# A change to a kernel

A Trainium2 kernel in Tile for eight cores. Each change is traced through the code before it is run; then its result is given, and at the end why.

## The inputs

From the reference program:

~~~python
D_MODEL = 2048
BATCH = 1
SEQ = 512
DEPTH = 1
POOL_WINDOWS = (2, 4, 8, 16)
POOL_GROUPS = 4
POOL_GROUP_DIM = D_MODEL // 16
POOL_WIDTH = POOL_GROUPS * POOL_GROUP_DIM
GDN_HEAD_DIM = 128
GDN_HEADS = (3 * D_MODEL // 8) // GDN_HEAD_DIM
GDN_WIDTH = GDN_HEADS * GDN_HEAD_DIM
GDN_CONV = 4
GDN_CHUNK = 64
LRU_BLOCK_DIM = 128
LRU_WIDTH = D_MODEL - POOL_WIDTH - GDN_WIDTH
LRU_BLOCKS = LRU_WIDTH // LRU_BLOCK_DIM
LRU_CONV = 4
LRU_C = 8.0
IN_SIZES = (POOL_WIDTH, GDN_WIDTH, GDN_WIDTH, GDN_WIDTH, GDN_WIDTH, GDN_HEADS, GDN_HEADS, LRU_WIDTH, LRU_WIDTH)
IN_COLS = POOL_WIDTH + 4 * GDN_WIDTH + 2 * GDN_HEADS + 2 * LRU_WIDTH
D_FF = 3 * D_MODEL
FFN_CONV = 3
EPS = 1e-6
kernel_name = 'hymba_pool_gdn_rglru_convffn'
~~~

The reference program's inputs, by name, type and shape, before any split over the cores:

~~~text
x: bfloat16 [1, 512, 2048]
norm1_w: bfloat16 [1, 2048]
w_in: bfloat16 [1, 2048, 5132]
pool_w: bfloat16 [1, 4, 128, 128]
pool_b: bfloat16 [1, 4, 128]
pool_scale: bfloat16 [1, 512]
gdn_conv_w: bfloat16 [1, 4, 2304]
gdn_a_log: bfloat16 [1, 6]
gdn_dt_bias: bfloat16 [1, 6]
gdn_norm_w: bfloat16 [1, 128]
lru_conv_w: bfloat16 [1, 4, 768]
lru_conv_b: bfloat16 [1, 768]
lru_wa: bfloat16 [1, 6, 128, 128]
lru_ba: bfloat16 [1, 768]
lru_wx: bfloat16 [1, 6, 128, 128]
lru_bx: bfloat16 [1, 768]
lru_lambda: bfloat16 [1, 768]
w_out: bfloat16 [1, 2048, 2048]
norm2_w: bfloat16 [1, 2048]
ffn_up: bfloat16 [1, 2048, 12288]
ffn_conv_w: bfloat16 [1, 3, 6144]
ffn_down: bfloat16 [1, 6144, 2048]
final_norm_w: bfloat16 [2048]
~~~

## The kernel

This version passes the check below. Parts that the changes do not touch are left out, as marked.

~~~python
import numpy as np
import ml_dtypes
from concourse import mybir
import concourse.bass as bass
from concourse.mybir import AluOpType as A, ActivationFunctionType as F
BF = mybir.dt.bfloat16
F32 = mybir.dt.float32
GROUPS = [list(range(8))]
ALL8 = ("core_a", "core_b", "hbm")
LEVELS = (1, 2, 4, 8, 16, 32, 64)
EPS = 1e-6
def input_shard_spec():
    return {
        "x": (None, ALL8, None),
        "w_out": (None, None, ALL8),
        "ffn_down": (None, ALL8, None),
        "ffn_conv_w": (None, None, ALL8),
    }
def const_tables():
# ... lines 20 to 27 stand in the diff
    for b in LEVELS[:-1]:
        masks.append(((q // b) % 2 == 0) & (p // b == q // b + 1))
    cb2 = np.stack(masks, 1).astype(ml_dtypes.bfloat16)
    sel = np.zeros((128, 4, 64))
    for j in range(4):
        for k in range(128):
            sel[k, j, 16 * j + k % 16] = 1
    m16 = np.zeros((128, 64), np.float32)
    for a in range(64):
# ... lines 37 to 46 stand in the diff
            for s in range(max(0, t - w + 1), t + 1):
                band[g, s, 0, t] += 1.0 / min(t + 1, w)
                band[g, s, 1, t] += 1.0 / w
            for s in range(t - w + 1, 0):
# ... lines 51 to 57 stand in the diff
    out = outs[0][0]
    V, S, G, T = nc.vector, nc.scalar, nc.gpsimd, nc.tensor
    dma = nc.sync.dma_start
    tabs = {k: nc.inline_tensor(v, name="tab_" + k) for k, v in const_tables().items()}
    pid = nc.sync.partition_id()
    h6 = pid % 6
    p4 = pid % 4
    win = ins["w_in"][0].rearrange("(k p) f -> p k f", p=128)
    up = ins["ffn_up"][0].rearrange("(k p) f -> p k f", p=128)
    with (
        tc.sbuf_pool(name="keep", bufs=1) as keep,
        tc.psum_pool(name="ps", bufs=1) as pp,
        tc.manual_schedule(engines={mybir.EngineType.Activation, mybir.EngineType.SP}),
    ):
        cnt = [0]
        def bank(i, dtype=F32, shape=None):
            cnt[0] += 1
            if shape is None:
                shape = [128, 512] if dtype == F32 else [128, 1024]
            return pp.tile(shape, dtype, name="bk%d_%d" % (i, cnt[0]), tag="bank%d" % i)
        rot = [0]
        def mm(dtype=F32, shape=None):
# ... lines 80 to 91 stand in the diff
        PT = kt([128, 57], F32, "PT")
        y2_all = kt([128, 8, 2, 512], BF, "y2_all")
        yg_all = kt([128, 8, 512], BF, "yg_all")
        x1_all = [kt([128, 8, 512], BF, "x1_all%d" % m) for m in range(2)]
        ss_all = kt([8, 512], F32, "ss_all")
        xr64 = kt([64, 8, 256], BF, "xr64")
        xo = kt([64, 8, 256], BF, "xo")
# ... lines 99 to 112 stand in the diff
        wb = {n: et([128, 16, 128], BF, "w_" + n) for n in ("q", "k", "v", "xr")}
        cb2 = et([128, 14, 128], BF, "cb2")
        band = et([128, 3, 128], BF, "band")
# ... lines 116 to 133 stand in the diff
        dma(out=prm[27:39, :], in_=ins["gdn_conv_w"][0].rearrange("t (j h c) -> t j h c", j=3, c=128)[:, :, bass.ds(h6, 1), :].rearrange("t j a c -> (t j a) c"))
        dma(out=prm[23:27, :], in_=ins["lru_conv_w"][0][:, bass.ds(c0, 128)])
        for r, nm in ((17, "lru_conv_b"), (18, "lru_ba"), (19, "lru_bx"), (20, "lru_lambda")):
            dma(out=prm[r:r + 1, :], in_=ins[nm][0:1, bass.ds(c0, 128)])
        dma(out=prm[21:22, :], in_=ins["pool_b"][0][bass.ds(p4, 1), :])
        dma(out=prm[22:23, :], in_=ins["pool_scale"][0:1, bass.ds(128 * p4, 128)])
# ... lines 140 to 147 stand in the diff
        dma(out=wawx[:, 0, :], in_=ins["lru_wa"][0][bass.ds(h6, 1)].rearrange("a p c -> (a p) c"))
        dma(out=wawx[:, 1, :], in_=ins["lru_wx"][0][bass.ds(h6, 1)].rearrange("a p c -> (a p) c"))
        dma(out=band[:], in_=tabs["band"][bass.ds(p4, 1)].rearrange("a p b c -> (a p) b c"))
        dma(out=poolw[:], in_=ins["pool_w"][0][bass.ds(p4, 1)].rearrange("a p c -> (a p) c"))
        def load_up(gv, i, t):
            dma(out=t[:], in_=up[:, :, bass.ds(6144 * gv + 256 * i + 768 * pid, 256)])
# ... lines 154 to 164 stand in the diff
            sems=9)
        cc = cc_cm.__enter__()
        sems = iter(cc.sems)
        def bcast(dst, src, **kw):
            s = next(sems)
# ... lines 170 to 201 stand in the diff
        col = lambda i: PT[:, i:i + 1]
        dg = et([128, 16, 128], BF, "dg")
        for t in range(4):
            for j in range(3):
                V.tensor_scalar(dg[:, 4 * j + t, :], ident, col(27 + 3 * t + j), None, A.mult)
            V.tensor_scalar(dg[:, 12 + t, :], ident, col(23 + t), None, A.mult)
# ... lines 208 to 230 stand in the diff
        pg = bank(5)
        T.matmul(pg[:, 0:4], lhsT=tri, rhs=gcol(GG), start=True, stop=True)
        T.matmul(pg[:, 4:8], lhsT=onesf, rhs=gcol(GG), start=True, stop=True)
        V.tensor_copy(gs[:, GC:GC + 2, :], pg[:, 0:8].rearrange("p (a b) -> p a b", a=2))
        V.tensor_tensor(gcol(KDS), gcol(GL), gcol(GC), A.subtract)
        S.activation(gcol(EG), gcol(GC), F.Exp)
        S.activation(gcol(KDS), gcol(KDS), F.Exp)
        S.activation(gcol(EGL), gcol(GL), F.Exp)
        V.tensor_tensor(gcol(KBS), gcol(BE), gcol(EG), A.mult)
        V.tensor_scalar(gcol(VBS), gcol(BE), 0.5, None, A.mult)
        trg = et([128, 4, 128], F32, "trg")
        idb = et([128, 4, 128], F32, "idb")
        egI = et([128, 4, 128], BF, "egI")
        for n in range(4):
            V.tensor_scalar(trg[:, n, :], tri, gs[:, GG, n:n + 1], None, A.mult)
        for n in range(4):
            V.tensor_scalar(idb[:, n, :], identf, gs[:, BE, n:n + 1], None, A.mult)
            G.tensor_scalar(egI[:, n, :], ident, gs[:, EGL, n:n + 1], None, A.mult)
        pgr = bank(6)
        T.matmul(pgr[:], lhsT=onesf, rhs=trg[:].rearrange("p n t -> p (n t)"), start=True, stop=True)
        pbr = bank(7)
        T.matmul(pbr[:], lhsT=onesf, rhs=idb[:].rearrange("p n t -> p (n t)"), start=True, stop=True)
        dua = et([128, 4, 128], F32, "dua")
        dla = et([128, 4, 128], F32, "dla")
        for n in range(4):
            V.tensor_scalar(dua[:, n, :], pgr[:, 128 * n:128 * n + 128], gs[:, GC, n:n + 1], 0.0, A.subtract, A.min)
            V.tensor_scalar(dla[:, n, :], pgr[:, 128 * n:128 * n + 128], gs[:, GC, n:n + 1], 0.0, A.subtract, A.max)
        DU = et([128, 4, 128], BF, "DU")
        DL = et([128, 4, 128], BF, "DL")
        DUb = et([128, 4, 128], BF, "DUb")
        DLb = et([128, 4, 128], BF, "DLb")
        DUi = et([128, 4, 128], BF, "DUi")
        eGr = et([128, 512], BF, "eGr")
        S.activation(DU[:], dua[:], F.Exp)
        S.activation(DL[:], dla[:], F.Exp, scale=-1.0)
        S.activation(eGr[:], pgr[:], F.Exp)
        V.tensor_tensor(DUb[:], DU[:], pbr[:].rearrange("p (n t) -> p n t", n=4), A.mult)
# ... lines 268 to 281 stand in the diff
        V.tensor_tensor(lp[:, 1:2], lp[:, 0:1], col(20), A.max)
        S.activation(lp[:, 2:3], lp[:, 1:2], F.Exp, scale=-1.0)
        S.activation(lp[:, 3:4], lp[:, 2:3], F.Ln, bias=one1)
        V.scalar_tensor_tensor(lp[:, 4:5], lp[:, 0:1], 0.0, lp[:, 3:4], A.max, A.add)
        V.tensor_scalar(lp[:, 5:6], lp[:, 4:5], -4.0, None, A.mult)
        V.tensor_scalar(lp[:, 6:7], lp[:, 4:5], 4.0, None, A.mult)
        hb = et([128, 4], F32, "hb")
# ... lines 289 to 298 stand in the diff
            p = mm()
# ... lines 300 to 336 stand in the diff
            T.matmul(pkk[:, c], lhsT=kT[:, c], rhs=kT[:, c], start=True, stop=True)
# ... lines 338 to 353 stand in the diff
            T.transpose(pkt[:, c], kT[:, c], ident)
        ktok = et([128, 4, 128], BF, "ktok")
        S.activation(ktok[:], pkt[:, 0:512].rearrange("p (n t) -> p n t", n=4), F.Copy)
# ... lines 357 to 384 stand in the diff
            rowst = Rt[:].rearrange("p n (j two b) -> p n j two b", two=2, b=b)
            nj = 64 // b
            py = bank(4, F32)
            pyv = py[:, 0:256].rearrange("p (n j b) -> p n j b", n=4, b=b)
            for n in range(4):
                T.matmul(pyv[:, n], lhsT=LB[b][:, n, :], rhs=rows[:, n, :, 1, :], start=True, stop=True)
            y = et([128, 4, 64], BF, "y%d" % (LEVELS.index(b) % 2))
            S.activation(y[:].rearrange("p n f -> p (n f)"), py[:, 0:256], F.Copy)
            if not last:
                pz = bank(5, F32)
                pzv = pz[:, 0:256].rearrange("p (n j b) -> p n j b", n=4, b=b)
                for n in range(4):
                    T.matmul(pzv[:, n], lhsT=UB[b][:, n, :], rhs=rowst[:, n, :, 0, :], start=True, stop=True)
                z = et([128, 4, 64], BF, "z%d" % (LEVELS.index(b) % 2))
                V.tensor_copy(z[:].rearrange("p n f -> p (n f)"), pz[:, 0:256])
            p1 = bank(6, F32)
            for n in range(4):
                T.matmul(p1[:, 64 * n:64 * n + 64], lhsT=Rt[:, n, :], rhs=y[:, n, :], start=True, stop=True)
            if not last:
                p2 = bank(7, F32)
                for n in range(4):
                    T.matmul(p2[:, 64 * n:64 * n + 64], lhsT=R[:, n, :], rhs=z[:, n, :], start=True, stop=True)
            for n in range(0, 4, 4):
                V.tensor_tensor(rows[:, :, :, 1, :], rows[:, :, :, 1, :],
                                p1[:, 0:256].rearrange("p (n j b) -> p n j b", n=4, b=b), A.subtract)
                if not last:
# ... lines 411 to 421 stand in the diff
        T.matmul(pi[:], lhsT=wawx[:, 1, :], rhs=xc[:], start=True, stop=True)
        tr = et([128, 512], F32, "tr")
        ti = et([128, 512], BF, "ti")
# ... lines 425 to 486 stand in the diff
            T.matmul(pw[n // 2][:, 256 * (n % 2):256 * (n % 2) + 256], lhsT=R[:, n, :], rhs=kv[:, n, :], start=True, stop=True)
        S.activation(wcu[:, 0:2, :], pw[0][:].rearrange("p (n t) -> p n t", n=2), F.Copy)
        V.tensor_copy(wcu[:, 2:4, :], pw[1][:].rearrange("p (n t) -> p n t", n=2))
        wc = lambda n: wcu[:, n, 0:128]
        uc = lambda n: wcu[:, n, 128:256]
        pA = bank(6)
        AT = et([128, 2, 128], BF, "AT")
        for n in (1, 2):
            T.matmul(pA[:, 128 * n - 128:128 * n], lhsT=wc(n), rhs=kd[:, n, :], start=True, stop=True)
        V.tensor_tensor(AT[:], egI[:, 1:3, :], pA[:, 0:256].rearrange("p (n t) -> p n t", n=2), A.subtract)
        st_ps = bank(7)
        SS = et([128, 3, 128], BF, "SS")
        for n in range(3):
            c = slice(128 * n, 128 * n + 128)
# ... lines 501 to 504 left out
        pQ = bank(5)
        for n in range(1, 4):
            T.matmul(pQ[:, 128 * n - 128:128 * n], lhsT=wc(n), rhs=att[:, n, :], start=True, stop=True)
        Qe = et([128, 3, 128], BF, "Qe")
        V.tensor_tensor(Qe[:], qd[:, 128:512].rearrange("p (n t) -> p n t", n=3), pQ[:, 0:384].rearrange("p (n t) -> p n t", n=3), A.subtract)
        po = bank(4)
        for n in range(4):
            c = slice(128 * n, 128 * n + 128)
# ... lines 513 to 528 stand in the diff
        og = et([128, 512], BF, "og")
        V.tensor_tensor(og[:], po[:], gz[:], A.mult)
        pon = bank(6)
        T.matmul(pon[:], lhsT=ones, rhs=osq[:], start=True, stop=True)
        lno = et([128, 512], F32, "lno")
        ro = et([128, 512], BF, "ro")
        S.activation(lno[:], pon[:], F.Ln, scale=1.0 / 128, bias=eps1)
        S.activation(ro[:], lno[:], F.Exp, scale=-0.5)
        yg = et([128, 512], BF, "yg")
        V.tensor_tensor(yg[:], og[:], ro[:], A.mult)
        bcast(yg_all[:], yg[:], repeat="R p f -> S p R f")
        x1s = [et([128, 512], BF, "x1s%d" % m) for m in range(2)]
        x1q = et([128, 2, 512], BF, "x1q")
        order = [("l", j) for j in range(6)] + [("p", j) for j in range(4)]
        po1 = [mm(), mm()]
        for m in range(2):
            mc = slice(128 * m, 128 * m + 128)
            for i, (kind, j) in enumerate(order):
                kk = j if kind == "p" else 10 + j
                T.matmul(po1[m][:], lhsT=wout[:, kk, mc], rhs=y2_all[:, j, 1 if kind == "p" else 0, :], start=(i == 0), stop=False)
            for r in range(8):
                T.matmul(po1[m][:, 64 * r:64 * r + 64], lhsT=xo[:, r, mc], rhs=ident[0:64, 0:64], start=False, stop=False)
        n2col = et([128, 2], F32, "n2col")
        n2r = et([2, 128], BF, "n2r")
        dma(out=n2r[:], in_=ins["norm2_w"][0].rearrange("(k p) -> k p", p=128)[bass.ds(2 * pid, 2), :])
        pn2 = bank(7, BF)
        T.transpose(pn2[:, 0:2], n2r[:], ident[0:2, 0:2])
        V.tensor_copy(n2col[:], pn2[:, 0:2])
        for m in range(2):
            mc = slice(128 * m, 128 * m + 128)
            for j in range(6):
                T.matmul(po1[m][:], lhsT=wout[:, 4 + j, mc], rhs=yg_all[:, j, :], start=False, stop=(j == 5))
            S.activation(x1s[m][:], po1[m][:], F.Copy, scale=n2col[:, m:m + 1])
            bcast(x1_all[m][:], x1s[m][:], repeat="R p f -> S p R f")
            V.tensor_copy(x1T[:, m, :], po1[m][:])
            V.tensor_tensor(x1q[:, m, :], x1T[:, m, :], x1T[:, m, :], A.mult)
        pq = bank(6)
        for m in range(2):
            T.matmul(pq[0:1, :], lhsT=ones[:, 0:1], rhs=x1q[:, m, :], start=(m == 0), stop=(m == 1))
        ssr = et([1, 512], F32, "ssr")
        V.tensor_copy(ssr[:], pq[0:1, :])
        bcast(ss_all[:], ssr[:], repeat="R p f -> S (R p) f")
        cc_cm.__exit__(None, None, None)
        early_cm.__exit__(None, None, None)
        late_cm = tc.sbuf_pool(name="late", bufs=1, reuse_waits="tile")
        late = late_cm.__enter__()
        lt = lambda shape, dtype, name: late.tile(shape, dtype, name=name, tag=name)
        down = lt([128, 6, 2048], BF, "down")
        for gv in range(2):
            for i in (1, 2):
                upw[gv][i] = lt([128, 16, 256], BF, "upw%d_%d" % (gv, i))
        y2f = y2_all[:].rearrange("p r a f -> p (r a f)")
# ... lines 581 to 586 stand in the diff
        dma(out=down[:], in_=ins["ffn_down"][0].rearrange("(k p) f -> p k f", p=128))
        for j in range(4):
            dma(out=fnw[16 * j:16 * j + 16, :], in_=ins["final_norm_w"][512 * j:512 * j + 512].partition_broadcast(16))
        pr2 = bank(7)
        T.matmul(pr2[:], lhsT=onesf[0:8, :], rhs=ss_all[:], start=True, stop=True)
        lr2 = lt([128, 512], F32, "lr2")
        r2 = lt([128, 512], BF, "r2")
        S.activation(lr2[:], pr2[:], F.Ln, scale=1.0 / 2048, bias=eps1)
        S.activation(r2[:], lr2[:], F.Exp, scale=-0.5)
        x1r = lt([128, 4, 256], BF, "x1r")
        px = bank(5, BF)
        for i in range(4):
# ... lines 599 to 604 stand in the diff
            nb[0] = (nb[0] + 1) % 7
            return bank(nb[0])
        for f in range(6):
            pgv = []
            for gv in range(2):
                p = fbank()
                for m in range(2):
                    for r in range(8):
                        T.matmul(p[:], lhsT=upw[gv][f // 2][:, 2 * r + m, 128 * (f % 2):128 * (f % 2) + 128], rhs=x1_all[m][:, r, :],
# ... lines 614 to 618 left out
            w3 = lambda t: col(39 + 6 * t + f)
            cv = lt([128, 512], BF, "cv%d" % (f % 2))
            V.tensor_scalar(cv[:], gp[:, 2:514], w3(2), None, A.mult)
            V.scalar_tensor_tensor(cv[:], gp[:, 1:513], w3(1), cv[:], A.mult, A.add)
            V.scalar_tensor_tensor(cv[:], gp[:, 0:512], w3(0), cv[:], A.mult, A.add)
            gl = lt([128, 512], BF, "gl%d" % (f % 2))
            S.activation(gl[:], cv[:], F.Gelu_apprx_tanh)
            vv = lt([128, 512], BF, "vv%d" % (f % 2))
            V.tensor_tensor(vv[:], pgv[1][:], r2[:], A.mult)
            V.tensor_tensor(act[f][:], vv[:], gl[:], A.mult)
        vpid = nc.vector.partition_id()
# ... lines 630 to 639 stand in the diff
                    if j % 2:
                        S.activation(part[:, 512 * j:512 * j + 512], p[:], F.Copy)
                    else:
                        V.tensor_copy(part[:, 512 * j:512 * j + 512], p[:])
                own = part[:, bass.ds(vpid * 256, 256)]
                V.tensor_tensor(own, own, x1r[:, t, :], A.add)
# ... lines 646 to 658 stand in the diff
                fo = lt([64, 512], BF, "fo%d" % t)
                V.scalar_tensor_tensor(fo[:], pf[0:64, :], fs[:, 2:3], fnw[:], A.mult, A.mult)
                s = next(sems)
                inc = cc.remote_dma_broadcast_einops(e4[t][:], fo[:], remote_sem=s, repeat="R p f -> S p R f")
# ... lines 663 to 666 stand in the diff
~~~

## The check

Each version is built for the chip and then run in the instruction-level simulator with its race detector on. The run must end, and the outputs must be finite and agree with the reference within bounds. A version can fail by a data race, a semaphore race, a deadlock, NaN or inf, wrong values, a read of memory that it has not written, or a refusal by the build. The simulator fills memory that was never written with NaN and refuses most reads of bytes that still belong to an earlier tile. Tile gives a tile its slot at its first write; tiles of one tag take their slots in the order in which the code first writes them, while other ready work may be reordered; a deadlock over slots is found when the kernel is built.

## Change 1, to the kernel above

~~~diff
--- before.py
+++ after.py
@@ -20,8 +20,7 @@
     p = np.arange(128)[:, None]
     q = np.arange(128)[None, :]
     ident = (p == q)
-    cf = np.stack([(p <= q), np.ones((128, 128)), (p % 64 == q % 64), ident], 1).astype(np.float32)
-    cb1 = np.stack([ident, np.ones((128, 128))], 1).astype(ml_dtypes.bfloat16)
+    cb1 = ident.astype(ml_dtypes.bfloat16)
     masks = [(p <= q)]
     for b in LEVELS:
         masks.append(((p // b) % 2 == 0) & (q // b == p // b + 1))
@@ -37,10 +36,13 @@
         for b in range(64):
             if a % 16 == b % 16:
                 m16[a, b] = 1
-    absel = np.zeros((12, 6, 2), np.float32)
+    absel = np.zeros((13, 6, 3), np.float32)
     for h in range(6):
         absel[h, h, 0] = 1
         absel[6 + h, h, 1] = 1
+        absel[12, h, 2] = 1
+    oh12 = np.zeros((13, 128), np.float32)
+    oh12[12] = 1
     band = np.zeros((4, 128, 3, 128))
     for g, w in enumerate((2, 4, 8, 16)):
         for t in range(128):
@@ -51,7 +53,7 @@
                 band[g, 128 + s, 2, t] += 1.0 / w
             band[g, t, 0, t] -= 1
             band[g, t, 1, t] -= 1
-    return dict(cf=cf, cb1=cb1, cb2=cb2, sel=sel.astype(ml_dtypes.bfloat16), m16=m16, absel=absel,
+    return dict(oh12=oh12, cb1=cb1, cb2=cb2, sel=sel.astype(ml_dtypes.bfloat16), m16=m16, absel=absel,
                 band=band.astype(ml_dtypes.bfloat16))
 def kernel(tc, ins, outs):
     nc = tc.nc
@@ -80,12 +82,14 @@
             rot[0] = (rot[0] + 1) % 4
             return bank(rot[0], dtype, shape)
         kt = lambda shape, dtype, name: keep.tile(shape, dtype, name=name, tag=name)
-        cf = kt([128, 4, 128], F32, "cf")
-        cb1 = kt([128, 2, 128], BF, "cb1")
+        ident = kt([128, 128], BF, "ident")[:]
+        ones = kt([128, 128], BF, "ones")[:]
+        onesf = kt([128, 128], F32, "onesf")[:]
         sel = kt([128, 4, 64], BF, "sel")
         m16 = kt([64, 64], F32, "m16")
-        absel = kt([12, 2], F32, "absel")
-        eps_t = kt([128, 4], F32, "eps_t")
+        absel = kt([13, 3], F32, "absel")
+        oh12 = kt([13, 128], F32, "oh12")
+        eps_t = kt([128, 5], F32, "eps_t")
         prm = kt([57, 128], BF, "prm")
         n1r = kt([16, 128], BF, "n1r")
         n1 = kt([128, 16], F32, "n1")
@@ -99,14 +103,13 @@
         wout = kt([128, 16, 256], BF, "wout")
         upw = [[kt([128, 16, 256], BF, "upw%d_%d" % (gv, i)) if i < 1 else None for i in range(3)] for gv in range(2)]
         x1T = kt([128, 2, 512], BF, "x1T")
-        tri, onesf, fold, identf = (cf[:, i, :] for i in range(4))
-        ident, ones = cb1[:, 0, :], cb1[:, 1, :]
         early_cm = tc.sbuf_pool(name="early", bufs=1, reuse_waits="tile")
         early = early_cm.__enter__()
-        shared = {"xt": "P0", "dua": "P0", "lnt_k": "P0", "la": "P0", "ssr": "P0", "sq": "P1", "dla": "P1", "lnt_q": "P1",
-                  "m2": "P1", "xs": "P2", "trg": "P2", "tr": "P2", "ab_all": "P3", "idb": "P3", "nth": "P3",
-                  "lnm": "P4", "lno": "P4", "bi": "P5", "x1q": "P5", "w_q": "W0", "w_pool": "W0", "w_k": "W1", "w_gr": "W1",
-                  "w_v": "W2", "w_z": "W2"}
+        shared = {"xt": "P0", "dua": "P0", "la": "P0", "ssr": "P0", "dla": "P1", "lnt_q": "P1",
+                  "m2": "P1", "sq": "P2", "trg": "P2", "tr": "P2", "idb": "P3", "nth": "P3",
+                  "lnm": "P4", "lno": "P4", "lnt_k": "P4", "bi": "P5", "x1q": "P5", "lrs": "P5",
+                  "w_k": "W0", "w_gr": "W0", "w_q": "W1", "w_z": "W1", "w_v": "W2", "w_pool": "W2",
+                  "sqt_q": "sqt_k", "rk_q": "rk_k", "uT": "s_k", "u": "tq", "dT": "tv", "osq": "tz", "og": "zz", "hh": "ti"}
         et = lambda shape, dtype, name: early.tile(shape, dtype, name=name, tag=shared.get(name, name))
         xt = et([128, 1024], BF, "xt")
         wab = et([128, 16, 12], BF, "wab")
@@ -116,18 +119,19 @@
         poolw = et([128, 128], BF, "poolw")
         wawx = et([128, 2, 128], BF, "wawx")
         alog = et([128, 2], BF, "alog")
-        hTm = [et([128, 8, 64], BF, "hTm%d" % i) for i in range(2)]
+        hTm = [et([128, 4, 2, 64], BF, "hTm%d" % i) for i in range(2)]
         hT = [et([128, 8, 8, 64], BF, "hT%d" % i) for i in range(2)]
-        ab_all = et([12, 8, 64], F32, "ab_all")
+        ab_all = et([13, 8, 64], F32, "ab_all")
         xin = ins["x"][0]
         for h in range(2):
             dma(out=xt[64 * h:64 * h + 64, :], in_=xin[:, 1024 * h:1024 * h + 1024])
+        S.dma_start(out=ident, in_=tabs["cb1"][:, :])
         S.dma_start(out=n1r[:], in_=ins["norm1_w"][0].rearrange("(k p) -> k p", p=128))
-        S.dma_start(out=cb1[:], in_=tabs["cb1"][:, :, :])
-        S.dma_start(out=cf[:], in_=tabs["cf"][:, :, :])
+        S.preload_act_table_set("natural_log_exp_and_others")
         dma(out=wab[:], in_=win[:, :, 3584:3596])
-        dma(out=wb["q"][:], in_=win[:, :, bass.ds(512 + 128 * h6, 128)])
+        dma(out=wb["k"][:], in_=win[:, :, bass.ds(1280 + 128 * h6, 128)])
         dma(out=absel[:], in_=tabs["absel"][:, bass.ds(h6, 1), :].rearrange("p a b -> p (a b)"))
+        dma(out=oh12[:], in_=tabs["oh12"][:, :])
         dma(out=alog[:, 0:1], in_=ins["gdn_a_log"][0:1, bass.ds(h6, 1)].partition_broadcast(128).rearrange("p a b -> p (a b)"))
         dma(out=alog[:, 1:2], in_=ins["gdn_dt_bias"][0:1, bass.ds(h6, 1)].partition_broadcast(128).rearrange("p a b -> p (a b)"))
         c0 = 128 * h6
@@ -140,8 +144,8 @@
         dma(out=prm[0:16, :], in_=ins["norm2_w"][0].rearrange("(k p) -> k p", p=128))
         dma(out=prm[16:17, :], in_=ins["gdn_norm_w"][0:1, :])
         dma(out=prm[39:57, :], in_=ins["ffn_conv_w"][0].rearrange("t (m c) -> (t m) c", c=128))
+        dma(out=wb["q"][:], in_=win[:, :, bass.ds(512 + 128 * h6, 128)])
         dma(out=cb2[:], in_=tabs["cb2"][:, :, :])
-        dma(out=wb["k"][:], in_=win[:, :, bass.ds(1280 + 128 * h6, 128)])
         dma(out=wb["v"][:], in_=win[:, :, bass.ds(2048 + 128 * h6, 128)])
         dma(out=xr64[:], in_=xin.rearrange("r (s f) -> r s f", s=8))
         dma(out=wb["xr"][:], in_=win[:, :, bass.ds(3596 + 128 * h6, 128)])
@@ -154,11 +158,14 @@
         def load_w(name, src):
             wb[name] = et([128, 16, 128], BF, "w_" + name)
             dma(out=wb[name][:], in_=src)
+        G.memset(ones, 1.0)
+        G.memset(onesf, 1.0)
+        V.memset(eps_t[:, 4:5], 4 * EPS)
         V.memset(eps_t[:, 0:1], EPS)
         V.memset(eps_t[:, 1:2], 1.0)
         V.memset(eps_t[:, 2:3], float(np.log(0.5)))
         V.memset(eps_t[:, 3:4], float(np.log(128.0 ** -0.5)))
-        eps1, one1, lnhalf, lnq = (eps_t[:, i:i + 1] for i in range(4))
+        eps1, one1, lnhalf, lnq, eps4 = (eps_t[:, i:i + 1] for i in range(5))
         cc_cm = tc.collective(
             replica_groups=GROUPS,
             shared_outs=[hT[0][:], hT[1][:], ab_all[:], xo[:], y2_all[:], yg_all[:], x1_all[0][:], x1_all[1][:], ss_all[:]],
@@ -170,32 +177,42 @@
             inc = cc.remote_dma_broadcast_einops(dst, src, remote_sem=s, **kw)
             cc.wait_inc(s, inc, acquire=[dst])
         sq = et([128, 1024], BF, "sq")
-        st = et([128, 4], F32, "st")
-        S.activation(sq[:], xt[:], F.Square, accum_out=st[:, 0:1])
-        ps = bank(4)
-        T.matmul(ps[:, 0:1], lhsT=fold, rhs=st[:, 0:1], start=True, stop=True)
-        S.activation(st[:, 1:2], ps[:, 0:1], F.Ln, bias=eps1, scale=1.0 / 2048)
-        S.activation(st[:, 2:3], st[:, 1:2], F.Exp, scale=-0.5)
-        xs = et([128, 1024], BF, "xs")
-        V.tensor_scalar(xs[:], xt[:], st[:, 2:3], None, A.mult)
+        zc = et([128, 13], F32, "zc")
+        fold = et([128, 64], F32, "fold")
+        V.memset(zc[:], 0.0)
+        S.activation(sq[:], xt[:], F.Square, accum_out=zc[:, 12:13])
+        V.tensor_tensor(fold[:], ident[:, 0:64], ident[:, 64:128], A.add)
+        pst = [bank(6, BF), bank(4, BF)]
+        for b in range(8):
+            T.transpose(pst[b // 4][:, 128 * (b % 4):128 * (b % 4) + 128], xt[:, 128 * b:128 * b + 128], ident)
         pn = bank(5, BF)
         T.transpose(pn[:, 0:16], n1r[:], ident[0:16, 0:16])
         V.tensor_copy(n1[:], pn[:, 0:16])
-        pst = bank(6, BF)
-        for b in range(8):
-            T.transpose(pst[:, 128 * b:128 * b + 128], xs[:, 128 * b:128 * b + 128], ident)
-        pv = pst[:].rearrange("p (b h r) -> p b h r", b=8, h=2)
-        for h in range(2):
-            V.tensor_tensor(hTm[h][:], pv[:, :, h, :], n1[:, 8 * h:8 * h + 8].unsqueeze(2).to_broadcast([128, 8, 64]), A.mult)
-        bcast(hT[0][:], hTm[0][:], repeat="R p k f -> S p R k f")
+        n1v = n1[:].rearrange("p (h b) -> p b h", h=2)
+        for i in range(2):
+            V.tensor_tensor(hTm[i][:], pst[i][:, 0:512].rearrange("p (b h r) -> p b h r", b=4, h=2),
+                            n1v[:, 4 * i:4 * i + 4, :].unsqueeze(3).to_broadcast([128, 4, 2, 64]), A.mult)
+        bcast(hT[0][:], hTm[0][:].rearrange("p b h r -> p (b h) r"), repeat="R p k f -> S p R k f")
         psab = bank(7)
+        T.matmul(psab[0:13, 0:64], lhsT=zc[:], rhs=fold[:], start=True, stop=False)
         for k in range(16):
-            T.matmul(psab[0:12, 0:64], lhsT=wab[:, k, :], rhs=hTm[k // 8][:, k % 8, :], start=(k == 0), stop=(k == 15))
-        abm = et([12, 64], F32, "abm")
-        V.tensor_copy(abm[:], psab[0:12, 0:64])
+            T.matmul(psab[0:12, 0:64], lhsT=wab[:, k, :], rhs=hTm[(k % 8) // 4][:, k % 4, k // 8, :], start=False, stop=(k == 15))
+        abm = et([13, 64], F32, "abm")
+        V.tensor_copy(abm[:], psab[0:13, 0:64])
         bcast(ab_all[:], abm[:], repeat="R p f -> S p R f")
-        bcast(hT[1][:], hTm[1][:], repeat="R p k f -> S p R k f")
-        bcast(xo[:], xr64[:], rearrange="R p S f -> S p R f")
+        bcast(hT[1][:], hTm[1][:].rearrange("p b h r -> p (b h) r"), repeat="R p k f -> S p R k f")
+        abf = ab_all[:].rearrange("p r f -> p (r f)")
+        prs = bank(6)
+        T.matmul(prs[:], lhsT=oh12[:], rhs=abf, start=True, stop=True)
+        lrs = et([128, 512], F32, "lrs")
+        rs = et([128, 512], F32, "rs")
+        S.activation(lrs[:], prs[:], F.Ln, scale=1.0 / 2048, bias=eps1)
+        S.activation(rs[:], lrs[:], F.Exp, scale=-0.5)
+        tri = et([128, 128], F32, "tri")
+        identf = et([128, 128], F32, "identf")
+        V.tensor_copy(tri[:], cb2[:, 0, :])
+        V.tensor_copy(identf[:], ident)
+        tri, identf = tri[:], identf[:]
         pprm = bank(5, BF)
         T.transpose(pprm[:, 0:57], prm[:], ident[0:57, 0:57])
         V.tensor_copy(PT[:], pprm[:, 0:57])
@@ -208,23 +225,26 @@
         gs = et([128, 20, 4], F32, "gs")
         gcol = lambda i: gs[:, i, :]
         pab = bank(4)
-        abf = ab_all[:].rearrange("p r f -> p (r f)")
-        pabv = pab[:, 0:8].rearrange("p (n c) -> p n c", c=2)
+        pabv = pab[:, 0:12].rearrange("p (n c) -> p n c", c=3)
         for n in range(4):
             T.matmul(pabv[:, n, :], lhsT=abf[:, 128 * n:128 * n + 128], rhs=absel[:], start=True, stop=True)
         al = et([128, 4], F32, "al")
         V.tensor_copy(al[:, 0:2], alog[:])
         S.activation(al[:, 2:3], al[:, 0:1], F.Exp)
         V.tensor_scalar(al[:, 3:4], al[:, 2:3], -1.0, None, A.mult)
-        XA, XN, AB, E1, L1, SPL, GG, GC, GL, NB, EB, BE, EG, KBS, KDS, EGL, VBS = range(17)
-        V.tensor_scalar(gcol(XA), pabv[:, :, 0], al[:, 1:2], None, A.add)
+        XA, XN, AB, E1, L1, SPL, GG, GC, GL, NB, EB, BE, EG, KBS, KDS, EGL, VBS, RS = range(18)
+        S.activation(gcol(RS), pabv[:, :, 2], F.Ln, scale=1.0 / 2048, bias=eps1)
+        S.activation(gcol(RS), gcol(RS), F.Exp, scale=-0.5)
+        V.tensor_tensor(gcol(XA), pabv[:, :, 0], gcol(RS), A.mult)
+        V.tensor_tensor(gcol(NB), pabv[:, :, 1], gcol(RS), A.mult)
+        V.tensor_scalar(gcol(XA), gcol(XA), al[:, 1:2], None, A.add)
         V.tensor_scalar(gcol(XN), gcol(XA), -1.0, None, A.mult)
         V.tensor_tensor(gcol(AB), gcol(XA), gcol(XN), A.max)
         S.activation(gcol(E1), gcol(AB), F.Exp, scale=-1.0)
         S.activation(gcol(L1), gcol(E1), F.Ln, bias=one1)
         V.scalar_tensor_tensor(gcol(SPL), gcol(XA), 0.0, gcol(L1), A.max, A.add)
         V.tensor_scalar(gcol(GG), gcol(SPL), al[:, 3:4], None, A.mult)
-        V.tensor_scalar(gcol(NB), pabv[:, :, 1], -1.0, 80.0, A.mult, A.min)
+        V.tensor_scalar(gcol(NB), gcol(NB), -1.0, 80.0, A.mult, A.min)
         S.activation(gcol(EB), gcol(NB), F.Exp)
         V.tensor_scalar(gcol(EB), gcol(EB), 1.0, None, A.add)
         V.reciprocal(gcol(BE), gcol(EB))
@@ -268,14 +288,6 @@
         for n in range(4):
             V.tensor_scalar(DLb[:, n, :], DL[:, n, :], gs[:, BE, n:n + 1], None, A.mult)
         bc4 = lambda m: m.unsqueeze(1).to_broadcast([128, 4, 128])
-        DMU, DML = {}, {}
-        for i, b in enumerate(LEVELS):
-            DMU[b] = et([128, 4, 128], BF, "DMU%d" % b) if b < 64 else None
-            DML[b] = et([128, 4, 128], BF, "DML%d" % b)
-        for i, b in enumerate(LEVELS):
-            if b < 64:
-                G.tensor_tensor(DMU[b][:], DUb[:], bc4(cb2[:, 1 + i, :]), A.mult)
-                G.tensor_tensor(DML[b][:], DLb[:], bc4(cb2[:, 8 + i, :]), A.mult)
         G.tensor_tensor(DUi[:], DU[:], bc4(cb2[:, 0, :]), A.mult)
         lp = et([128, 8], F32, "lp")
         V.tensor_scalar(lp[:, 0:1], col(20), -1.0, None, A.mult)
@@ -289,10 +301,11 @@
         V.tensor_scalar(hb[:, 0:2], PT[:, 18:20], 0.5, None, A.mult)
         V.tensor_scalar(hb[:, 2:3], col(16), 0.5, None, A.mult)
         def proj(name, pbank):
-            for k in range(16):
-                T.matmul(pbank[:], lhsT=wb[name][:, k, :], rhs=hT[k // 8][:, :, k % 8, :], start=(k == 0), stop=(k == 15))
+            ks = [k for i in range(2) for k in range(16) if (k % 8) // 4 == i]
+            for i, k in enumerate(ks):
+                T.matmul(pbank[:], lhsT=wb[name][:, k, :], rhs=hT[(k % 8) // 4][:, :, (k % 4) * 2 + k // 8, :], start=(i == 0), stop=(i == 15))
         raw = {}
-        for n in ("q", "k", "v", "xr"):
+        for n in ("k", "q", "v", "xr"):
             raw[n] = et([128, 515], BF, "raw_" + n)
             G.memset(raw[n][:, 0:3], 0.0)
         def conv4(name, j):
@@ -300,37 +313,34 @@
             for t in range(4):
                 T.matmul(p[:], lhsT=dg[:, 4 * j + t, :], rhs=raw[name][:, t:t + 512], start=(t == 0), stop=(t == 3))
             return p
-        silu_qk = {}
         pj = {}
-        pj["q"] = mm(); proj("q", pj["q"])
-        V.tensor_copy(raw["q"][:, 3:515], pj["q"][:])
-        load_w("pool", win[:, :, bass.ds(128 * p4, 128)])
-        pj["k"] = mm(); proj("k", pj["k"])
-        load_w("gr", win[:, :, bass.ds(4364 + 128 * h6, 128)])
-        V.tensor_copy(raw["k"][:, 3:515], pj["k"][:])
-        pc = {}
-        pc["q"] = conv4("q", 0)
-        pc["k"] = conv4("k", 1)
-        for n in ("q", "k"):
-            silu_qk[n] = et([128, 512], BF, "s_" + n)
-            S.activation(silu_qk[n][:], pc[n][:], F.Silu)
-        qk = {}
-        tmp = {}
-        for n in ("k", "q"):
+        def project(n):
+            pj[n] = mm()
+            proj(n, pj[n])
+            V.tensor_tensor(raw[n][:, 3:515], pj[n][:], rs[:], A.mult)
+        def l2norm(n, src, eps, bk, b=None):
             sqt = et([128, 512], BF, "sqt_" + n)
-            V.tensor_tensor(sqt[:], silu_qk[n][:], silu_qk[n][:], A.mult)
-            pss = bank(4 if n == "k" else 5)
+            V.tensor_tensor(sqt[:], src[:], src[:], A.mult)
+            pss = bank(bk) if bk is not None else mm()
             T.matmul(pss[:], lhsT=ones, rhs=sqt[:], start=True, stop=True)
             lnt = et([128, 512], F32, "lnt_" + n)
-            S.activation(lnt[:], pss[:], F.Ln, bias=eps1)
+            S.activation(lnt[:], pss[:], F.Ln, bias=eps)
             rk = et([128, 512], BF, "rk_" + n)
-            if n == "k":
+            if b is None:
                 S.activation(rk[:], lnt[:], F.Exp, scale=-0.5)
             else:
-                S.activation(rk[:], lnt[:], F.Exp, scale=-0.5, bias=lnq)
-            qk[n] = et([128, 512], BF, "n_" + n)
-            V.tensor_tensor(qk[n][:], silu_qk[n][:], rk[:], A.mult)
-        kT, qT = qk["k"], qk["q"]
+                S.activation(rk[:], lnt[:], F.Exp, scale=-0.5, bias=b)
+            o = et([128, 512], BF, "n_" + n)
+            V.tensor_tensor(o[:], src[:], rk[:], A.mult)
+            return o
+        project("k")
+        load_w("gr", win[:, :, bass.ds(4364 + 128 * h6, 128)])
+        pck = conv4("k", 1)
+        sk = et([128, 512], BF, "s_k")
+        S.preload_act_table_set("silu_and_others")
+        S.activation(sk[:], pck[:], F.Silu)
+        S.preload_act_table_set("natural_log_exp_and_others")
+        kT = l2norm("k", sk, eps1, 4)
         pkk = bank(6)
         for n in range(4):
             c = slice(128 * n, 128 * n + 128)
@@ -338,16 +348,30 @@
         kkb = et([128, 4, 128], BF, "kkb")
         S.activation(kkb[:], pkk[:].rearrange("p (n t) -> p n t", n=4), F.Copy)
         UB, LB = {}, {}
-        UB, LB = DMU, dict(DML)
-        LB[64] = et([128, 4, 128], BF, "LB64")
+        for b in LEVELS[:-1]:
+            UB[b] = et([128, 4, 128], BF, "UB%d" % b)
+            LB[b] = et([128, 4, 128], BF, "LB%d" % b)
+        U = et([128, 4, 128], BF, "U")
+        L = et([128, 4, 128], BF, "L")
         R = et([128, 4, 128], BF, "R")
         Rt = et([128, 4, 128], BF, "Rt")
-        V.tensor_tensor(UB[1][:], kkb[:], DMU[1][:], A.mult)
-        V.tensor_tensor(LB[1][:], kkb[:], DML[1][:], A.mult)
+        LB[64] = L
+        def blocks(e, b):
+            i = LEVELS.index(b)
+            e.tensor_tensor(LB[b][:], L[:], bc4(cb2[:, 8 + i, :]), A.mult)
+            e.tensor_tensor(UB[b][:], U[:], bc4(cb2[:, 1 + i, :]), A.mult)
+        V.tensor_tensor(L[:], kkb[:], DLb[:], A.mult)
+        V.tensor_tensor(U[:], kkb[:], DUb[:], A.mult)
+        blocks(V, 1)
         V.tensor_tensor(R[:], bc4(ident), UB[1][:], A.subtract)
-        V.tensor_tensor(LB[2][:], kkb[:], DML[2][:], A.mult)
         V.tensor_tensor(Rt[:], bc4(ident), LB[1][:], A.subtract)
-        V.tensor_tensor(UB[2][:], kkb[:], DMU[2][:], A.mult)
+        blocks(V, 2)
+        blocks(G, 4)
+        blocks(G, 8)
+        blocks(V, 16)
+        blocks(V, 32)
+        V.memset(L[0:64, :, :], 0.0)
+        V.memset(L[64:128, :, 64:128], 0.0)
         pkt = bank(7, BF)
         for n in range(4):
             c = slice(128 * n, 128 * n + 128)
@@ -357,28 +381,22 @@
         kv = et([128, 4, 256], BF, "kv")
         kd = et([128, 4, 128], BF, "kd")
         pb3 = lambda i: gs[:, i, :].unsqueeze(2).to_broadcast([128, 4, 128])
-        pj["v"] = mm(); proj("v", pj["v"])
-        V.tensor_copy(raw["v"][:, 3:515], pj["v"][:])
+        project("q")
         load_w("z", win[:, :, bass.ds(2816 + 128 * h6, 128)])
+        project("v")
+        load_w("pool", win[:, :, bass.ds(128 * p4, 128)])
         dma(out=wout[:], in_=ins["w_out"][0].rearrange("(k p) f -> p k f", p=128))
         dma(out=sel[:], in_=tabs["sel"][:, :, :])
         dma(out=m16[:], in_=tabs["m16"][0:64, :])
         for gv in range(2):
             load_up(gv, 0, upw[gv][0])
+        pcq = conv4("q", 0)
         pcv = conv4("v", 2)
-        pj["xr"] = mm(); proj("xr", pj["xr"])
-        V.tensor_copy(raw["xr"][:, 3:515], pj["xr"][:])
-        pcx = conv4("xr", 3)
-        tv = et([128, 512], BF, "tv")
-        S.activation(tv[:], pcv[:], F.Tanh, scale=0.5)
-        v2 = et([128, 512], BF, "v2")
-        V.scalar_tensor_tensor(v2[:], tv[:], 1.0, pcv[:], A.add, A.mult)
-        xc = et([128, 512], BF, "xc")
-        S.activation(xc[:], pcx[:], F.Identity, bias=col(17))
-        for b in (4, 16, 8, 32):
-            e = G if b in (4, 16) else V
-            e.tensor_tensor(LB[b][:], kkb[:], DML[b][:], A.mult)
-            e.tensor_tensor(UB[b][:], kkb[:], DMU[b][:], A.mult)
+        S.preload_act_table_set("gelu_apprx_tanh_and_others")
+        tq = et([128, 512], BF, "tq")
+        S.activation(tq[:], pcq[:], F.Tanh, scale=0.5)
+        q2 = et([128, 512], BF, "q2")
+        V.scalar_tensor_tensor(q2[:], tq[:], 1.0, pcq[:], A.add, A.mult)
         def inv_level(b):
             last = b == 64
             rows = R[:].rearrange("p n (j two b) -> p n j two b", two=2, b=b)
@@ -411,11 +429,18 @@
                     V.tensor_tensor(rowst[:, :, :, 0, :], rowst[:, :, :, 0, :],
                                     p2[:, 0:256].rearrange("p (n j b) -> p n j b", n=4, b=b), A.subtract)
         inv_level(2)
+        tv = et([128, 512], BF, "tv")
+        S.activation(tv[:], pcv[:], F.Tanh, scale=0.5)
+        v2 = et([128, 512], BF, "v2")
+        V.scalar_tensor_tensor(v2[:], tv[:], 1.0, pcv[:], A.add, A.mult)
         G.tensor_tensor(kv[:, :, 0:128], ktok[:], pb3(KBS), A.mult)
         G.tensor_tensor(kd[:], ktok[:], pb3(KDS), A.mult)
-        V.tensor_tensor(DML[64][:], kkb[:], DLb[:], A.mult)
-        V.memset(LB[64][:], 0.0)
-        V.tensor_copy(LB[64][64:128, :, 0:64], DML[64][64:128, :, 0:64])
+        inv_level(4)
+        project("xr")
+        pcx = conv4("xr", 3)
+        xc = et([128, 512], BF, "xc")
+        S.activation(xc[:], pcx[:], F.Identity, bias=col(17))
+        inv_level(8)
         pr = mm()
         T.matmul(pr[:], lhsT=wawx[:, 0, :], rhs=xc[:], start=True, stop=True)
         pi = mm()
@@ -425,62 +450,40 @@
         nth = et([128, 512], F32, "nth")
         S.activation(tr[:], pr[:], F.Tanh, scale=0.5, bias=hb[:, 0:1])
         S.activation(ti[:], pi[:], F.Tanh, scale=0.5, bias=hb[:, 1:2])
-        inv_level(4)
+        pvt = mm(BF)
+        for n in range(4):
+            c = slice(128 * n, 128 * n + 128)
+            T.transpose(pvt[:, c], v2[:, c], ident)
+        V.tensor_tensor(kv[:, :, 128:256], pvt[:, 0:512].rearrange("p (n t) -> p n t", n=4), pb3(VBS), A.mult)
+        inv_level(16)
         S.activation(nth[:], tr[:], F.Tanh, scale=lp[:, 6:7], bias=lp[:, 6:7])
         ixc = et([128, 512], BF, "ixc")
         V.scalar_tensor_tensor(ixc[:], ti[:], 1.0, xc[:], A.add, A.mult)
-        pvt = mm(BF)
-        for n in range(4):
-            c = slice(128 * n, 128 * n + 128)
-            T.transpose(pvt[:, c], v2[:, c], ident)
-        inv_level(8)
-        V.tensor_tensor(kv[:, :, 128:256], pvt[:, 0:512].rearrange("p (n t) -> p n t", n=4), pb3(VBS), A.mult)
+        pj["gr"] = mm(); proj("gr", pj["gr"])
+        gr = et([128, 512], BF, "gr")
+        V.tensor_tensor(gr[:], pj["gr"][:], rs[:], A.mult)
+        ggr = et([128, 512], BF, "ggr")
+        pj["z"] = mm(); proj("z", pj["z"])
+        zz = et([128, 512], BF, "zz")
+        V.tensor_tensor(zz[:], pj["z"][:], rs[:], A.mult)
+        inv_level(32)
+        S.activation(ggr[:], gr[:], F.Gelu_apprx_tanh)
+        tz = et([128, 512], BF, "tz")
+        gz = et([128, 512], BF, "gz")
+        S.activation(tz[:], zz[:], F.Tanh, scale=0.5)
+        V.scalar_tensor_tensor(gz[:], tz[:], 1.0, zz[:], A.add, A.mult)
+        G.tensor_scalar(gz[:], gz[:], hb[:, 2:3], None, A.mult)
+        S.preload_act_table_set("natural_log_exp_and_others")
+        inv_level(64)
+        qT = l2norm("q", q2, eps4, None, lnq)
+        qd = et([128, 512], BF, "qd")
+        G.tensor_tensor(qd[:], qT[:], eGr[:], A.mult)
         pat = mm()
         for n in range(4):
             c = slice(128 * n, 128 * n + 128)
             T.matmul(pat[:, c], lhsT=kT[:, c], rhs=qT[:, c], start=True, stop=True)
         att = et([128, 4, 128], BF, "att")
         V.tensor_tensor(att[:], pat[:].rearrange("p (n t) -> p n t", n=4), DUi[:], A.mult)
-        qd = et([128, 512], BF, "qd")
-        G.tensor_tensor(qd[:], qT[:], eGr[:], A.mult)
-        pj["gr"] = mm(); proj("gr", pj["gr"])
-        ggr = et([128, 512], BF, "ggr")
-        inv_level(16)
-        S.activation(ggr[:], pj["gr"][:], F.Gelu_apprx_tanh)
-        pj["z"] = mm(); proj("z", pj["z"])
-        tz = et([128, 512], BF, "tz")
-        gz = et([128, 512], BF, "gz")
-        pj["pool"] = mm(); proj("pool", pj["pool"])
-        uT = et([128, 512], BF, "uT")
-        V.tensor_copy(uT[:], pj["pool"][:])
-        pu = mm(BF)
-        for n in range(4):
-            T.transpose(pu[:, 128 * n:128 * n + 128], uT[:, 128 * n:128 * n + 128], ident)
-        u = et([128, 4, 128], BF, "u")
-        V.tensor_copy(u[:], pu[:, 0:512].rearrange("p (n c) -> p n c", n=4))
-        inv_level(32)
-        S.activation(tz[:], pj["z"][:], F.Tanh, scale=0.5)
-        V.scalar_tensor_tensor(gz[:], tz[:], 1.0, pj["z"][:], A.add, A.mult)
-        V.tensor_scalar(gz[:], gz[:], hb[:, 2:3], None, A.mult)
-        pd = mm()
-        for n in range(4):
-            c = slice(128 * n, 128 * n + 128)
-            T.matmul(pd[:, c], lhsT=u[:, n, :], rhs=band[:, 0 if n == 0 else 1, :], start=True, stop=(n == 0))
-            if n:
-                T.matmul(pd[:, c], lhsT=u[:, n - 1, :], rhs=band[:, 2, :], start=False, stop=True)
-        dT = et([128, 512], BF, "dT")
-        V.tensor_copy(dT[:], pd[:])
-        py_ = mm()
-        T.matmul(py_[:], lhsT=poolw[:], rhs=dT[:], start=True, stop=True)
-        y2 = et([128, 2, 512], BF, "y2")
-        V.tensor_scalar(y2[:, 1, :], py_[:], col(21), col(22), A.add, A.mult)
-        inv_level(64)
-        la = et([128, 512], F32, "la")
-        S.activation(la[:], tr[:], F.Exp, scale=lp[:, 5:6], bias=lp[:, 5:6])
-        m2 = et([128, 512], F32, "m2")
-        V.tensor_tensor(m2[:], la[:], la[:], A.mult)
-        V.scalar_tensor_tensor(m2[:], m2[:], 1.0, nth[:], A.add, A.mult)
-        V.tensor_scalar(m2[:], m2[:], 1e-18, None, A.max)
         pw = [bank(4), bank(5)]
         wcu = et([128, 4, 256], BF, "wcu")
         for n in range(4):
@@ -513,16 +516,43 @@
             T.matmul(po[:, c], lhsT=uc(n), rhs=att[:, n, :], start=True, stop=(n == 0))
             if n:
                 T.matmul(po[:, c], lhsT=SS[:, n - 1, :], rhs=Qe[:, n - 1, :], start=False, stop=True)
+        pj["pool"] = mm(); proj("pool", pj["pool"])
+        uT = et([128, 512], BF, "uT")
+        V.tensor_tensor(uT[:], pj["pool"][:], rs[:], A.mult)
+        pu = mm(BF)
+        for n in range(4):
+            T.transpose(pu[:, 128 * n:128 * n + 128], uT[:, 128 * n:128 * n + 128], ident)
+        u = et([128, 4, 128], BF, "u")
+        V.tensor_copy(u[:], pu[:, 0:512].rearrange("p (n c) -> p n c", n=4))
+        pd = mm()
+        for n in range(4):
+            c = slice(128 * n, 128 * n + 128)
+            T.matmul(pd[:, c], lhsT=u[:, n, :], rhs=band[:, 0 if n == 0 else 1, :], start=True, stop=(n == 0))
+            if n:
+                T.matmul(pd[:, c], lhsT=u[:, n - 1, :], rhs=band[:, 2, :], start=False, stop=True)
+        dT = et([128, 512], BF, "dT")
+        V.tensor_copy(dT[:], pd[:])
+        py_ = mm()
+        T.matmul(py_[:], lhsT=poolw[:], rhs=dT[:], start=True, stop=True)
+        y2 = et([128, 2, 512], BF, "y2")
+        V.tensor_scalar(y2[:, 1, :], py_[:], col(21), col(22), A.add, A.mult)
+        la = et([128, 512], F32, "la")
+        S.activation(la[:], tr[:], F.Exp, scale=lp[:, 5:6], bias=lp[:, 5:6])
+        m2 = et([128, 512], F32, "m2")
+        V.tensor_tensor(m2[:], la[:], la[:], A.mult)
+        V.scalar_tensor_tensor(m2[:], m2[:], 1.0, nth[:], A.add, A.mult)
+        V.tensor_scalar(m2[:], m2[:], 1e-18, None, A.max)
         mh = et([128, 512], BF, "mh")
         lnm = et([128, 512], F32, "lnm")
         S.activation(lnm[:], m2[:], F.Ln)
         S.activation(mh[:], lnm[:], F.Exp, scale=0.5, bias=lnhalf)
         V.memset(mh[:, 0:1], 0.5)
         bi = et([128, 512], F32, "bi")
-        V.tensor_tensor(bi[:], mh[:], ixc[:], A.mult)
+        G.tensor_tensor(bi[:], mh[:], ixc[:], A.mult)
         hh = et([128, 512], BF, "hh")
         V.tensor_tensor_scan(hh[:], la[:], bi[:], 0.0, A.mult, A.add)
         V.tensor_tensor(y2[:, 0, :], hh[:], ggr[:], A.mult)
+        bcast(xo[:], xr64[:], rearrange="R p S f -> S p R f")
         bcast(y2_all[:], y2[:], repeat="R p a f -> S p R a f")
         osq = et([128, 512], BF, "osq")
         S.activation(osq[:], po[:], F.Square)
@@ -581,6 +611,7 @@
         e3 = [y2f[:, 2048 * i:2048 * i + 2048] for i in range(4)]
         e4 = [lt([64, 8, 512], BF, "e4_%d" % i) for i in range(4)]
         fnw = lt([64, 512], BF, "fnw")
+        V.tensor_copy(upw[0][1][0:1, 0, 0:1], x1s[1][0:1, 0:1])
         for i in (1, 2):
             for gv in range(2):
                 load_up(gv, i, upw[gv][i])
@@ -599,6 +630,7 @@
             for m in range(2):
                 T.transpose(px[:, 256 * i + 128 * m:256 * i + 128 * m + 128], x1T[:, m, 128 * i:128 * i + 128], ident)
         V.tensor_copy(x1r[:].rearrange("p i c -> p (i c)"), px[:])
+        S.preload_act_table_set("gelu_apprx_tanh_and_others")
         act = [lt([128, 512], BF, "act%d" % f) for f in range(6)]
         nb = [0]
         def fbank():
@@ -630,10 +662,11 @@
         with tc.collective(replica_groups=GROUPS, shared_outs=e3 + [t[:] for t in e4], sems=8) as cc:
             sems = iter(cc.sems)
             outv = out.rearrange("(t R i) (j f) -> t j i R f", t=4, R=8, j=4)
-            for t in range(4):
+            S.preload_act_table_set("natural_log_exp_and_others")
+            def down_tile(t):
                 part = lt([128, 2048], BF, "part%d" % (t % 2))
                 for j in range(4):
-                    p = bank(4 * (t % 2) + j)
+                    p = bank(j)
                     for f in range(6):
                         T.matmul(p[:], lhsT=act[f][:, 128 * t:128 * t + 128], rhs=down[:, f, 512 * j:512 * j + 512],
                                  start=(f == 0), stop=(f == 5))
@@ -646,13 +679,14 @@
                 s = next(sems)
                 inc = cc.remote_dma_broadcast_einops(e3[t], part[:], remote_sem=s, rearrange="R (S i) f -> S (R i) f")
                 cc.wait_inc(s, inc, acquire=[e3[t]])
-                pf = bank(4 * (t % 2))
+            def final_tile(t):
+                pf = bank(4 + 2 * (t % 2))
                 for j in range(4):
                     T.matmul(pf[0:64, :], lhsT=sel[:, j, :], rhs=e3[t][:, 512 * j:512 * j + 512], start=(j == 0), stop=(j == 3))
                 fs = lt([64, 4], F32, "fs%d" % t)
                 fsq = lt([64, 512], BF, "fsq%d" % (t % 2))
                 S.activation(fsq[:], pf[0:64, :], F.Square, accum_out=fs[:, 0:1])
-                pf2 = bank(4 * (t % 2) + 1)
+                pf2 = bank(5 + 2 * (t % 2))
                 T.matmul(pf2[0:64, 0:1], lhsT=m16[:], rhs=fs[:, 0:1], start=True, stop=True)
                 S.activation(fs[:, 1:2], pf2[0:64, 0:1], F.Ln, scale=1.0 / 2048, bias=eps_t[0:64, 0:1])
                 S.activation(fs[:, 2:3], fs[:, 1:2], F.Exp, scale=-0.5)
@@ -663,4 +697,9 @@
                 cc.wait_inc(s, inc, acquire=[e4[t][:]])
                 for j in range(4):
                     dma(out=outv[t, j], in_=e4[t][16 * j:16 * j + 16, :, :])
+            down_tile(0)
+            for t in range(1, 4):
+                down_tile(t)
+                final_tile(t - 1)
+            final_tile(3)
         late_cm.__exit__(None, None, None)
~~~

### Trace

1. The diff, in order.
   - Tables: `cf` is dropped, `cb1` shrinks to [128,128], `absel` becomes [13,6,3], and `oh12` is added.
   - Keep pool: `ident`, `ones`, `onesf` and `oh12` become separate tiles, and `eps_t` gets 5 columns.
   - `shared`: tags P0–P5 and W0–W2 are regrouped, and eight aliases are added.
   - Norm 1: `hTm` becomes [128,4,2,64], `ab_all` [13,8,64]; the row scale `rs` is now applied after projection. Banks 4–7 are used.
   - Gates: `pab` has 3 columns per chunk, and slot `RS` is added.
   - `DMU`/`DML` are replaced by `L`, `U` and `blocks`.
   - Projections, q's l2norm, pool and LRU are reordered over mm banks 0–3. `xo` is broadcast later.
   - Late: one copy from `x1s[1]` into `upw[0][1]`.
   - Tail: `down_tile`/`final_tile` are interleaved on banks 0–3 and 4–7.

2. Layout of the norm. `pst[b // 4]` receives xt block b; its columns are 64h+r. `n1v` holds n1[8h+b] as (b,h), so `hTm[i][p,b,h,r]` is feature block k = 8h+4i+b. The gate read is `hTm[(k % 8) // 4][:, k % 4, k // 8, :]`: k=0 gives (0,0,0), k=6 gives (1,2,0), k=15 gives (1,3,1), which is 8+4+3. `proj` reads flat index `(k % 4) * 2 + k // 8`, matching "(b h)": k=15 gives 7. `ks` holds 16 entries, with start at 0 and stop at 15.

3. Is row 12 the sum of squares? `zc` is zeroed by V, then column 12 is filled by `accum_out=zc[:, 12:13]`; Tile orders these overlapping writes. `fold` is ident[:,0:64]+ident[:,64:128], so fold[p,r]=1 where p%64==r. The fp32 matmul starts psab[0:13]: rows 0–11 become zero and row 12 the sum. Sixteen matmuls with start=False then add to rows 0–11. The Trainium skill says a matmul without `first_mm` accumulates where the bit is set, which the first matmul did. Row 12 lies outside their 12 output rows, so its data stays.

4. Consumers of row 12. `oh12` is one on row 12, so `prs` broadcasts ab_all[12] over 128 partitions; shapes are K=13, M=128, N=512 fp32, one bank. `absel[12,h,2]=1` gives `pabv[:, :, 2]` per token. `range(18)` matches 18 names; RS=17 fits in 20 columns, and GC=7, GL=8 stay adjacent. XA and NB are scaled by RS before bias and sigmoid. The pool, gr, z, k, q, v and xr results are all multiplied by `rs`: no consumer of the raw projection is missed. Each V multiply has one PSUM and one SBUF input.

5. Constants. `tri` copies cb2[:,0,:], which is masks[0] = p<=q; `identf` copies ident. cb2 is loaded on SP before that. `ones` and `onesf` are G memsets into SBUF. `eps4` is written by `V.memset(eps_t[:, 4:5], 4 * EPS)`. No printed line still uses `cf`, `st`, `xs` or `silu_qk`.

6. q scaling: q2 = (tanh(x/2)+1)x = 2·silu. Then q2·rsqrt(4S+4eps) = silu·rsqrt(S+eps), and `lnq` gives the head factor. k uses true Silu with eps1. Agreement holds. The table preloads change only which set is resident; a build pass that loads a missing set is described by the Trainium skill.

7. Inverse blocks. `L`=kkb·DLb and `U`=kkb·DUb. LB[b] uses cb2[8+i], UB[b] uses cb2[1+i]: b=1 gives 8 and 1, b=32 gives 13 and 6, within 14. L aliases LB[64]: could the memsets destroy L before G has read it for b=4 and 8? All `blocks` calls precede `V.memset(L[0:64, :, :], 0.0)`, and Tile records those write-after-read edges. What remains is L[64:128,:,0:64], the same block as before.

8. SBUF tags, in write order. P0 xt, dua, la, ssr; P1 dla, lnt_q, m2; P2 sq, trg, tr; P3 idb, nth; P4 lnt_k, lnm, lno; P5 lrs, bi, x1q. Each predecessor's last reader is written before the next first write. tr's last reader is `la`, and no later P2 tile exists. W0 k then gr: gr loads after `project("k")`. W1 q then z, and W2 v then pool, follow suit. Aliases: s_k→uT after kT; tq→u after q2; tv→dT after v2; tz→osq and zz→og after gz; ti→hh after ixc. All aliased pairs are 1024 bytes. No cycle appears.

9. PSUM. mm slots: k1, convk 2, q3, v0, convq 1, convv 2, xr3, convx 0, pr1, pi2, pvt3, gr0, z1, qss2, pat3, pool0, pu1, pd2, py3, po1 on 0 and 1. Each earlier occupant is consumed before its successor in code order: convq by `q2` before `pr`, pvt by kv before `pat`. Early banks: pst 6/4, pn5, psab7, prs6, pprm5, pab4, pg5, pgr6, pbr7, pss4, pkk6, pkt7; each is read before reuse.

10. Space. Early growth: rs 2048, tri and identf 1024, own ab_all 2048, fold and zc about 308, q2/tq/gr/zz less s_q 3072; eight aliases save 8192. The net is about +300 bytes, and keep loses about 1 KiB. The fourteen block tiles are again fourteen. No growth to worry about.

11. Broadcasts. Nine in the first collective: hT0, ab_all, hT1, xo, y2, yg, x1 twice, ss, against `sems=9`. All cores share this order. xo is acquired before `T.matmul(po1[m]...lhsT=xo` reads it, and xr64 lives in keep.

12. `V.tensor_copy(upw[0][1][0:1, 0, 0:1], x1s[1][0:1, 0:1])` reads an early tile after `early_cm.__exit__`. Could the bytes already belong to a late tile? x1s was among the last tags of early; if slots follow the order of tags it sits near 125 KiB in the pool, while down (24 KiB) and the upw tiles (32 KiB) come first in late, so upw[0][1] would not overlap x1s. A self-wait of the copy on its own slot then does not arise. Tile's release depends on all accessors, and this copy is one, so later tiles over x1s wait for it. The following DMA rewrites the element in write order. Whether the builder objects to a read after pool exit is not printed, and no overwrite shows in the printed lines. This is the main residual doubt.

13. Does that copy stall SP in a cycle? `load_up` on SP waits for x1s[1], whose inputs `n2r` and wout are issued earlier on SP. No cycle.

14. Tail. Order: d0, d1, f0, d2, f1, d3, f2, f3, using eight semaphores of `sems=8`. `down_tile` banks 0–3 are released by the V/S copies. final banks are 4,5 for even t and 6,7 for odd, each read by Square and Ln before reuse two tiles later. part0 at t=2 waits for t=0's send. e3[t] and e4[t] differ per t. Cores wait only on earlier sends of their peers.

15. GpSimd additions: `bi`, the in-place `gz` and `blocks` use SBUF operands only, so no PSUM rule is touched. `gz`'s pointer scalar is the fp32 `hb[:, 2:3]`, already written.

16. Weighing. Arithmetic, slots, banks and semaphore counts close. The riskiest access is the late read of `x1s[1]`, closed by its place in the release dependencies and by x1s's likely address; it stays a modest risk of a refusal or stale read. The forecast is a pass.

Verdict before the run: it passes the check (chance of passing: 76 in 100).

### Result

The version deadlocked.

~~~text
concourse.bass_interp.DeadlockException: Deadlock detected!
Core 0, ins I-956, BassTilePoolBoundary (release boundary of pool early) from kernel.py::602 deadlocked waiting for instruction I-970, InstTensorCopy from kernel.py::614 to complete in instruction I-956
Core 0, ins I-956, BassTilePoolBoundary (release boundary of pool early) from kernel.py::602 deadlocked waiting for instruction I-1720, BassTileRelease from test.py::544 to start in instruction I-956
Core 0, ins I-957, BassTilePoolBoundary (alloc boundary of pool late) from kernel.py::604 deadlocked waiting for instruction I-956, BassTilePoolBoundary (release boundary of pool early) from kernel.py::602 to start in instruction I-957
Core 0, ins I-970, InstTensorCopy from kernel.py::614 deadlocked waiting for instruction I-957, BassTilePoolBoundary (alloc boundary of pool late) from kernel.py::604 to complete in instruction I-970
Core 0, ins I-971, InstDMACopy from kernel.py::157 deadlocked waiting for instruction I-957, BassTilePoolBoundary (alloc boundary of pool late) from kernel.py::604 to complete in instruction I-971
Core 0, ins I-971, InstDMACopy from kernel.py::157 deadlocked waiting for instruction I-970, InstTensorCopy from kernel.py::614 to complete in instruction I-971
Core 0, ins I-972, InstDMACopy from kernel.py::157 deadlocked waiting for instruction I-957, BassTilePoolBoundary (alloc boundary of pool late) from kernel.py::604 to complete in instruction I-972
Core 0, ins I-972, InstDMACopy from kernel.py::157 deadlocked waiting for instruction I-971, InstDMACopy from kernel.py::157 to start in instruction I-972
Core 0, ins I-973, InstDMACopy from kernel.py::157 deadlocked waiting for instruction I-957, B
~~~

## Trying a fix

The message closes a ring. I-956, releasing pool `early` (line 602), waits for I-970, the copy at line 614, and for release I-1720, likely that of `x1s[1]`. I-970 waits for I-957, allocating pool `late` (604), which waits for I-956. The new `V.tensor_copy(upw[0][1][0:1, 0, 0:1], x1s[1][0:1, 0:1])` set this off: it reads an early tile after `early_cm.__exit__` and writes a late tile. The loads I-971 and I-972 (157) queue behind it; the message is cut at I-973. A repair that keeps the copy in its place needs a source outside `early` that still holds the load behind the second output half. `x1T[:, 1, :]` is in `keep` and is copied from `po1[1]` after `x1s[1]`. Moving the copy before the exit would leave its late destination unallocated. No other printed line after the exit reads an early tile.

~~~diff
--- before.py
+++ after.py
@@ -612,5 +612,5 @@
         e4 = [lt([64, 8, 512], BF, "e4_%d" % i) for i in range(4)]
         fnw = lt([64, 512], BF, "fnw")
-        V.tensor_copy(upw[0][1][0:1, 0, 0:1], x1s[1][0:1, 0:1])
+        V.tensor_copy(upw[0][1][0:1, 0, 0:1], x1T[0:1, 1, 0:1])
         for i in (1, 2):
             for gv in range(2):
~~~

The copy then reads only `keep`, so releasing `early` no longer depends on an instruction that needs `late`. Its element is bf16 on both sides and is overwritten by `load_up`, so values and space stay the same. The deadlock at build may hide a later fault: row 12 of `psab` is written with `stop=False` and lies outside the rows of the matmul with `stop=True`. That risk is moderate, and a pass is more likely. Chance of passing: 77 in 100.

The patched version passed the check.

The run confirms that the release of `early` no longer waits on the copy, and that neither row 12 of `psab` nor the space of `early` fails the check. It does not show which tile I-1720 releases, and the patched version was not run on a chip. The patch cures the fault for the check. It gives up no part of the change: `load_up` still follows the second `po1` result. No other printed line needs mending.

## Why change 1 failed

The rule is that the release boundary of a pool waits for every instruction that reads or writes one of its tiles, and the alloc boundary of a pool entered next on its bytes waits for that release. The message shows both waits and names no address in either. Before the change, the printed lines after `early_cm.__exit__` took their on-chip operands from `keep`, `late` and PSUM, so none of them held `early` open.

On a chip. The build stops while the instructions are being ordered, so no program exists and nothing reaches a chip.

The trace in hindsight. Step 12 found the deciding line but closed it wrongly. For a self-wait it asked only whether `x1s` overlaps `upw[0][1]` in bytes, from a guessed address near 125 KiB. It also wrote "Tile's release depends on all accessors, and this copy is one". That sentence was half of the cycle, and it was not joined to the other half: the copy's output is in `late`, opened after `early` closes.

Step 13 looked for a cycle only through SP's `load_up` and ended "No cycle" without following the pool boundaries. Step 8's "No cycle appears" covers only tags inside `early`.

The forecast named the right access as the riskiest, but feared a refusal or a stale read. Step 16 also called that risk "closed by its place in the release dependencies", where that dependency is an edge of the cycle.

To carry over. When an instruction is added after one pool is exited and the next entered on its bytes, check which pool each operand comes from: one that reads or writes a tile of the closed pool and also touches a tile of the new one, or waits for an instruction that does, waits on itself through the release boundary of the one and the alloc boundary of the other, so an argument that the bytes of the two tiles do not overlap does not clear it.
